# A change to a kernel

A Trainium2 kernel in Tile. Each change is traced through the code before it is run; then its result is given, and at the end why.

## The inputs

From the reference program:

~~~python
D_MODEL = 1024
BATCH = 1
SEQ = 2048
DEPTH = 1
GRID_W = 64
CTX_LEN = 256
N_MIXERS = 2
N_A_LAYERS = (DEPTH + N_MIXERS - 1) // N_MIXERS
N_B_LAYERS = DEPTH // N_MIXERS
EPS = 1e-6
HG_EXPAND = 128
HG_HEADS = D_MODEL // HG_EXPAND
HG_DK = HG_EXPAND
HG_DV = D_MODEL // HG_HEADS
HG_F = HG_HEADS * HG_DK
CHUNK = 64
D_RNN = D_MODEL
LRU_BLOCKS = 4
LRU_BW = D_RNN // LRU_BLOCKS
LRU_CONV_W = 4
LRU_C = 8.0
D_FF = 2816
FFN_CONV_W = 3
kernel_name = "hybrid_hgrn2_rglru_convffn_prefix_dit"
_drawn_inputs = setup_inputs
def setup_inputs(seed: int = 0) -> dict:
    key = jax.random.key(seed)
    ks = iter(jax.random.split(key, 32))
    nrm = lambda shape, s: jax.random.normal(next(ks), shape, jnp.float32) * s
    D = D_MODEL
    a0 = jax.random.uniform(next(ks), (N_B_LAYERS, 2, D_RNN), jnp.float32, 0.9, 0.999)
    sig = a0 ** (1.0 / LRU_C)
    lam = jnp.log(sig) - jnp.log1p(-sig)
    return {
        "x": nrm((BATCH, SEQ, D), 1.0),
        "c": nrm((BATCH, D), 1.0),
        "ctx": nrm((BATCH, CTX_LEN, D), 1.0),
        "c_ctx": nrm((D,), 1.0),
        "w_ada": nrm((DEPTH, D, 6 * D), D ** -0.5),
        "b_ada": nrm((DEPTH, 6 * D), 0.02),
        "norm_g": 1.0 + nrm((DEPTH, 2, D), 0.02),
        "hg_w_in": nrm((N_A_LAYERS, D, 5 * D), D ** -0.5),
        "hg_lb_logits": nrm((N_A_LAYERS + 1, 2, HG_F), 0.1),
        "hg_gnorm": 1.0 + nrm((N_A_LAYERS, HG_DV), 0.02),
        "hg_w_out": nrm((N_A_LAYERS, D, D), D ** -0.5),
        "lru_w_in": nrm((N_B_LAYERS, D, 2 * D_RNN), D ** -0.5),
        "lru_conv_w": nrm((N_B_LAYERS, LRU_CONV_W, D_RNN), LRU_CONV_W ** -0.5),
        "lru_conv_b": nrm((N_B_LAYERS, D_RNN), 0.02),
        "lru_wa": nrm((N_B_LAYERS, 2, LRU_BLOCKS, LRU_BW, LRU_BW), LRU_BW ** -0.5),
        "lru_ba": nrm((N_B_LAYERS, 2, D_RNN), 0.02),
        "lru_wx": nrm((N_B_LAYERS, 2, LRU_BLOCKS, LRU_BW, LRU_BW), LRU_BW ** -0.5),
        "lru_bx": nrm((N_B_LAYERS, 2, D_RNN), 0.02),
        "lru_lambda": lam,
        "lru_w_out": nrm((N_B_LAYERS, D_RNN, D), D_RNN ** -0.5),
        "ffn_w_up": nrm((DEPTH, D, 2 * D_FF), D ** -0.5),
        "ffn_conv_w": nrm((DEPTH, FFN_CONV_W, 2 * D_FF), FFN_CONV_W ** -0.5),
        "ffn_conv_b": nrm((DEPTH, 2 * D_FF), 0.02),
        "ffn_w_down": nrm((DEPTH, D_FF, D), D_FF ** -0.5),
        "final_g": 1.0 + nrm((D,), 0.02),
    }
def setup_inputs(seed=0):
    import zlib
    import numpy as np
    out = dict(_drawn_inputs(seed))
    spreads = {}
    factors = {'ctx': 8.0,
     'c_ctx': 6.804,
     'norm_g': 3.368,
     'hg_lb_logits': 8.0,
     'hg_gnorm': 4.748,
     'ffn_conv_b': 5.261,
     'final_g': 2.82}
    for name, (base, spread) in spreads.items():
        noise = np.random.default_rng([zlib.crc32(name.encode()), seed]).standard_normal(out[name].shape)
        drawn = base * np.exp(spread * noise) if base else spread * noise
        out[name] = __import__('jax').numpy.asarray(drawn.astype(out[name].dtype))
    for name, factor in factors.items():
        out[name] = (out[name] * factor).astype(out[name].dtype)
    return out
~~~

## The kernel

This version passes the check below. Parts that the changes do not touch are left out, as marked.

~~~python
import numpy as np
from contextlib import ExitStack
import concourse.bass as bass
import concourse.tile as tile
import concourse.bacc as bacc
from concourse import mybir
from concourse.bass_utils import run_bass_kernel_spmd
F32 = mybir.dt.float32
F32R = mybir.dt.float32r
BF16 = mybir.dt.bfloat16
U32 = mybir.dt.uint32
AF = mybir.ActivationFunctionType
OP = mybir.AluOpType
# ... lines 14 to 16 left out
D = 1024
T = 2048
TC = 256
NH = 8
KT = 8
NT = T // 128
# ... lines 23 to 25 left out
HALF = T // 2
# ... lines 27 to 36 left out
NSC = 3
NS = 12
# ... lines 39 to 48 left out
def body(ctx, tc, a, out):
    nc = tc.nc
    pe, act, dve, pool, sp = nc.tensor, nc.scalar, nc.vector, nc.gpsimd, nc.sync
    cst = ctx.enter_context(tc.tile_pool(name="cst", bufs=1))
    dr = ctx.enter_context(tc.tile_pool(name="dr", bufs=1, space=DRAM))
    m_rows = [dr.tile([1, D], F32, name=f"m_row{i}") for i in range(4)]
    stash = [dr.tile([128, 2, NH, 2, 128], F32, name=f"stash{i}") for i in range(NT)]
# ... lines 56 to 58 left out
    ident = cst.tile([128, 128], F32, name="ident")
# ... lines 60 to 63 left out
        return cst.tile(list(shape), dt, name=name)
# ... lines 65 to 69 left out
    def split(h, l, src):
        act.activation(h, src, AF.Copy)
# ... lines 72 to 78 left out
    decb = small("decb", (128, NH, NT))
    def pool_(stack, name, bufs=1, **kw):
        return stack.enter_context(tc.tile_pool(name=name, bufs=bufs, reuse_waits="tile", **kw))
    def is_late(h, t):
        return h == NH - 1 and t == NT - 1
    def transpose4(xt, g, psp, tag, bufs):
        tp = psp.tile([128, 4, 128], F32, name="tp", tag=tag, bufs=bufs)
        for j in range(4):
            k = g * 4 + j
            pe.transpose(tp[:, j, :], xt[:, k * 128:(k + 1) * 128], ident)
        return tp
    def transpose_mod(xt, hm, g, psp, A, B, tag, bufs, on_act):
        modulate(transpose4(xt, g, psp, tag, bufs), hm, g, A, B, on_act)
    def modulate(tp, hm, g, A, B, on_act):
        for j in range(4):
            k = g * 4 + j
            if on_act:
                act.activation(hm[:, k, :], tp[:, j, :], AF.Identity, bias=B[:, k:k + 1],
                               scale=A[:, k:k + 1])
            else:
                dve.tensor_scalar(hm[:, k, :], tp[:, j, :], A[:, k:k + 1], B[:, k:k + 1],
# ... lines 100 to 103 left out
    Sf = hp.tile([128, NH, 128], F32, name="Sf")
    Sb = hp.tile([128, NH, 128], F32, name="Sb")
    late = Sf[:, 0:4]
# ... lines 107 to 110 left out
    fix = pool_(c1, "fix")
# ... lines 112 to 121 left out
    class Hidden:
        def __init__(self, u, unit, xp, ps, x=None):
            self.u, self.unit, self.xp, self.ps, self.x = u, unit, xp, ps, x
            self.sq = []
            self.nc = 128 * sum(t < 0 for t in GROUPS[unit // 3][unit % 3])
        def load(self):
            if self.x is None:
                self.x = self.xp.tile([128, KT, UN], F32, name="xT", tag="xT")
            sp.dma_start(self.x, a["xt"][self.unit])
        def squares(self, g):
            if not self.sq:
                parts.pop(("l", self.u), None)
                self.sq.append(place(PLACE["l", self.u], [128, KT, UN], F32, "sq"))
            ks = slice(g * 4, g * 4 + 4)
            act.activation(self.sq[0][:, ks], self.x[:, ks], AF.Square)
        def sums(self, i):
# ... lines 138 to 140 left out
        def scales(self):
# ... lines 142 to 144 left out
        def total(self):
            self.zs = z = self.ps.tile([128, NSC, 2], F32, name="zs", tag="tr")
            for s in range(NSC):
                pe.matmul(z[:, s], self.sq[0][:, 0, s * 128:(s + 1) * 128], ones[:, 0:2],
                          start=True, stop=True)
        def root(self):
            rs = self.xp.tile([128, NSC], F32, name="rsx", tag="rsx", bufs=2)
            rms_scale(rs, self.zs[:, :, 0], NSC, D)
            self.rs = rs
        def spread0(self):
            self.dg = self.xp.tile([128, NSC, 128], F32, name="dg", tag="dg")
            diag(self.dg, self.rs)
        def spread(self):
            z = self.ps.tile([128, 1, UN], F32, name="zr", tag="tr")
# ... lines 159 to 163 left out
        def modulate(self, k):
            for m, c in ((1, slice(0, self.nc)), (0, slice(self.nc, UN))):
# ... lines 166 to 169 left out
        def high(self, ks):
            act.activation(part("h", self.u)[:, ks], self.x[:, ks], AF.Copy)
# ... lines 172 to 174 left out
        def pairs(self):
            def pair(k):
                self.modulate(k)
                self.modulate(k + 1)
                self.high(slice(k, k + 2))
                self.low(slice(k, k + 2))
            return [lambda k=k: pair(k) for k in range(0, KT, 2)]
        def steps(self):
            return [lambda: (self.load(), self.squares(0), self.squares(1)),
                    lambda: [self.sums(i) for i in range(3)], self.scales,
                    lambda: (self.spread(), self.scaled(0), self.scaled(1))] + self.pairs()
    def diag(dst, w):
        n = w.shape[-1]
        dve.tensor_tensor(dst, ident.rearrange("p (o n) -> p o n", o=1).to_broadcast([128, n, 128]),
# ... lines 189 to 193 left out
    def head_tiles():
        feat = [tuple(wp.tile([128, KT, 128], F32R, name=n, tag=n) for n in ("wh", "wl"))
                for _ in range(2)]
        return feat, *[wp.tile([128, KT, 384], F32R, name=n, tag=n, bufs=1) for n in ("vh", "vl")]
# ... lines 198 to 207 left out
    def begin(xp, ps):
# ... lines 209 to 211 left out
        silv = sil.rearrange("p (two k) -> p k two", two=2)
        hid = [Hidden(u, u, xp, ps, x) for u, x in
               enumerate((place(5, [128, KT, UN], F32, "xT"), place(4, [128, KT, UN], F32, "xT"),
# ... lines 215 to 225 left out
        def high_w(ty):
            raws[ty] = raws[ty].rearrange("p (k n) -> p k n", k=KT)
            act.activation(type_parts(w, ty)[0], raws[ty], AF.Copy)
# ... lines 229 to 231 left out
        hid[0].load()
# ... lines 233 to 237 left out
        hid[1].load()
# ... lines 239 to 245 left out
        e2 = p0.tile([128, 2, 16], F32, name="e2")
        eb = p0.tile([128, 32], F32, name="eb")
        pool.memset(eb, float(np.e))
        bp = p0.tile([128, 8], F32, name="bp")
        acc = p0.tile([128, 2, 8], F32, name="dot")
# ... lines 251 to 257 stand in the diff
            qs = slice(q * 4, q * 4 + 4)
            diag(dgs[:, qs], sil[:, qs])
        def spread_s(q):
            qs = slice(q * 4, q * 4 + 4)
            pe.matmul(spread[q], ones, dgs[:, qs].rearrange("p s n -> p (s n)"),
                      start=True, stop=True)
        def copy_s(q):
            act.activation(silrow[:, q // 2, q % 2 * 512:(q % 2 + 1) * 512], spread[q], AF.Copy)
# ... lines 266 to 269 left out
            pool.tensor_tensor(e2f, eb, e2f, OP.pow)
            dve.scalar_tensor_tensor(bp, vec[:, V_BA + 8:V_BA + 16], 1.0, ng, OP.add, OP.mult)
        def bounds2():
            dve.tensor_tensor(mx, e2[:, 0], e2[:, 1], OP.add)
            dve.reciprocal(mx, mx)
# ... lines 275 to 281 stand in the diff
                          start=k == 0, stop=k == KT - 1)
            return z[:, :, 0]
        def dot(j, m):
            junk = xp.tile([128, D], F32, name="junk", tag="acc")
            dve.scalar_tensor_tensor(junk, blocks[j, 1], 1.0, silrow[:, m], OP.mult, OP.mult,
# ... lines 287 to 298 left out
        def gates(k):
            if not zs:
                zs.extend(ps.tile([128, UN], F32, name="z", tag="pj", bufs=3) for _ in range(2))
# ... lines 302 to 308 left out
        steps = {"lb": bounds, "lb2": bounds2}
        for q in range(4):
            for n, f in (("diag", diag_s), ("sr", spread_s), ("src", copy_s)):
                steps[f"{n}{q}"] = lambda f=f, q=q: f(q)
        for u, x in enumerate(hid[:2]):
            for i, n in enumerate(("sa", "sb", "sc")):
                steps[f"{n}{u}"] = lambda x=x, i=i: x.sums(i)
            for n, f in (("tot", x.total), ("rs", x.root), ("dg", x.spread0), ("spr", x.spread)):
                steps[f"{n}{u}"] = f
            for i in range(2):
                steps[f"sq{u}{i}"] = lambda x=x, i=i: x.squares(i)
                steps[f"u{u}{i}"] = lambda x=x, i=i: x.scaled(i)
        for j in range(KT):
            for i, n in enumerate("ab"):
                steps[f"dt{j}{n}"] = lambda j=j, i=i: dot(j, i)
            one = slice(j, j + 1)
            for n, f in (("pb", lambda j: ada(j, 0)), ("pa", lambda j: ada(j, 1)), ("B", shift),
                         ("A", scale), ("hm", hid[0].modulate), ("g", gates)):
                steps[f"{n}{j}"] = lambda j=j, f=f: f(j)
            steps[f"hi{j}"] = lambda s=one: hid[0].high(s)
            steps[f"lo{j}"] = lambda s=one: hid[0].low(s)
        for ty in range(5):
            steps[f"wh{ty}"] = lambda ty=ty: high_w(ty)
            steps[f"wl{ty}"] = lambda ty=ty: low_w(ty)
        for q in range(4):
            two = slice(2 * q, 2 * q + 2)
            steps[f"h1m{q}"] = lambda q=q: [hid[1].modulate(2 * q + i) for i in range(2)]
            steps[f"h1h{q}"] = lambda s=two: hid[1].high(s)
            steps[f"h1l{q}"] = lambda s=two: hid[1].low(s)
        for n in ORDER:
            steps[n]()
        return w, zs, hid
# ... lines 341 to 346 left out
    def w_out_part(v, k):
        if (v, k) not in wos:
# ... lines 349 to 355 left out
            wos.update({key: w[:, i] for i, key in enumerate(keys)})
        return wos[v, k]
    rest_of_wo = []
    def mixer_scan():
        xp = pool_(c1, "xp", side="right")
        ps = pool_(c1, "ps", space=PSUM)
        with tc.manual_schedule():
            head0, begun, hid = begin(xp, ps)
        c0.close()
        gp = pool_(c1, "gp", side="right")
# ... lines 366 to 371 left out
        def mask(name):
            m = fix.tile([128, 4, 32], F32, name=name)
# ... lines 374 to 393 left out
        pool.affine_select(out=my[:, 1::2], in_=my[:, 1::2], pattern=[[64, 2], [1, 32]],
                           compare_op=OP.is_ge, fill=0.0, base=32, channel_multiplier=-1)
        mxu = mx.rearrange("p a b -> p (a b)").bitcast(U32)
        myu = by_two(my).bitcast(U32)
        d1 = fix.tile([128, NS, SEG], BF16, name="d1")
# ... lines 399 to 423 stand in the diff
            lat = slice(g0, NS)
            nq = UN - 32 * g0
            vh, vl = part("h", u), part("l", u)
            slot = count["F"] % 2
            count["F"] += 1
            F = Fs[slot]
            n_todo = len(todo)
            def fill(m=1):
                done[0] += m
                while todo and (n_todo - len(todo)) * pace < done[0] * n_todo:
                    todo.pop(0)()
            done = [0]
            for d in range(2):
                if begun:
                    z = begun[d]
                else:
                    z = ps.tile([128, UN], F32, name="z", tag="pj", bufs=3)
                    mm3(z, *feat[d], vh, vl)
                zv = z.rearrange("p (c t) -> p c t", t=32)
                act.activation(F[:, d, :, 1:SEG], zv if d else zv[:, :, 31::-1], AF.Sigmoid)
# ... lines 444 to 449 stand in the diff
            def values(s, n):
                z = ps.tile([128, n], F32, name="z", tag="pj", bufs=3)
# ... lines 452 to 473 stand in the diff
                qz = ps.tile([128, nq], F32, name="z", tag="pj", bufs=3)
                mm3(qz, wvh[:, :, 256:384], wvl[:, :, 256:384], vh, vl)
            act.activation(q, qz, AF.Sigmoid)
            dve.tensor_tensor(q, qz, q, OP.mult)
            if not s0:
                fill(2)
            S = gp.tile([128, 2, NS, SEG], F32, name="S", tag="S")
            for d in range(2):
                dve.tensor_tensor_scan(S[:, d].rearrange("p c t -> p (c t)"),
                                       F[:, d].rearrange("p c t -> p (c t)"),
                                       d1.rearrange("p c t -> p (c t)"), 0.0, OP.mult, OP.max)
            ke = gp.tile([128, 2, NS, 32], F32, name="ke", tag="ke", bufs=2)
# ... lines 486 to 488 left out
            for d in range(2):
                Fr = F[:, d, lat].rearrange("p c t -> p (c t)")[:, ::-1]
                dr_ = d1[:, lat].rearrange("p c t -> p (c t)")[:, ::-1]
                dve.tensor_tensor_scan(Fr, Fr, dr_, 1.0, OP.mult, OP.max)
            rt = gp.tile([128, 2, NS], F32, name="rt", tag="rt", bufs=2)
            dve.reciprocal(rt[:, :, lat], S[:, :, lat, 32])
            qp = gp.tile([128, 3, NS, 32], F32, name="qp", tag="qp", bufs=2)
            qv = q.rearrange("p (c t) -> p c t", t=32)
            dve.tensor_tensor(qp[:, 0, lat], qv, F[:, 0, lat, 32:0:-1], OP.mult)
            dve.tensor_tensor(qp[:, 1, lat], qv, F[:, 1, lat, 1:SEG], OP.mult)
            tot = S[:, :, :, 32].rearrange("p d (s g) -> p d s g", g=4)
            TB, TX = TBs[slot], TXs[slot]
            sd = gp.tile([128, 2, NSC], F32, name="sd", tag="sd", bufs=2)
# ... lines 502 to 505 left out
            pool.tensor_tensor(sd, pre[:, :, :, 3], tot[:, :, :, 3], OP.mult)
# ... lines 507 to 509 left out
            pool.tensor_copy(decb[:, h, tiles[s0]:tiles[-1] + 1], sd[:, 1, s0:])
# ... lines 511 to 514 left out
            def scaled(dst, src, w):
                w = w[..., None].to_broadcast(list(w.shape) + [32])
                dve.tensor_tensor(dst, src, w, OP.mult)
            def seg(x):
                return x.rearrange("p (s g) t -> p s g t", g=4)[:, s0:]
            TBf = TB.rearrange("p r s g -> p r (s g)")
            kd = gp.tile([128, 2, NS, 32], F32, name="kd", tag="kd")
            scaled(kd, ke, TBf[:, 1:3])
            qi = gp.tile([128, 2, NS, 32], F32, name="qi", tag="qi", bufs=2)
            scaled(qi[:, :, lat], qp[:, 0:2, lat], TBf[:, 0:4:3, lat])
            far = seg(qp[:, 2])
            scaled(far[:, :, 0::2], seg(qp[:, 1])[:, :, 0:2], TX[:, s0:, 0::2])
            scaled(far[:, :, 1::2], seg(qp[:, 0])[:, :, 2:4], TX[:, s0:, 1::2])
            def walk(x, *ap):
                return bass.AP(tensor=x.tensor, offset=x.offset, ap=[list(x.ap[0]), *ap])
            def every_other(x, n, odd):
                return walk(x[:, 0, g0 + odd], [(NS + 1 - 2 * odd) * n, 2],
                             [2 * n, (NS - g0) // 2], [1, n])
            kx = gp.tile([128, NS, 32], F32, name="kx", tag="kx", bufs=2)
            act.activation(kx[:, g0:].rearrange("p (a c) t -> p c a t", c=2),
                           every_other(ke, 32, 0), AF.Copy)
            for x, odd in ((ke, 1), (qp, 0)):
# ... lines 537 to 577 stand in the diff
                dve.copy_predicated(by_two(af.rearrange("p (a b) -> p a b", b=32)), myu,
# ... lines 579 to 621 stand in the diff
                c = i * D
                for k in range(KT):
                    raw = rawp.tile([128, D], F32, name="raw", tag="raw")
                    sp.dma_start(raw, a["w_ada"][k * 128:(k + 1) * 128, c:c + D])
                    if k == 0:
# ... lines 627 to 632 left out
                for n in range(2):
                    z = ps.tile([1, 512], F32, name="z", tag="pj", bufs=3)
                    pe.matmul(z, ones[:, 0:1], acc[:, n * 512:(n + 1) * 512], start=True, stop=True)
                    act.activation(row[:, n * 512:(n + 1) * 512], z, AF.Copy)
                sp.dma_start(m_rows[i], row)
                yield
        def gate1():
            g1 = xp.tile([128, D], F32, name="g1", tag="xT")
            gate_row(g1, 0, 2 * D)
            g1s.append(g1)
        def out_weight(k):
# ... lines 644 to 648 left out
            else:
                rest_of_wo.append(raw)
        def last_tile():
            t, ko, rows = NT - 1, {}, gp.tile([128, 2, NS], F32, name="rt", tag="rt", bufs=2)
            parts_ = ((0, slice(0, 4)), (1, slice(4, NH - 1)))
            ois, n = {}, lambda hs: slice(0, hs.stop - hs.start)
            ss, rs = rows[:, 0, 0:NH - 1], rows[:, 1, 0:NH - 1]
            def load():
                for p, hs in parts_:
                    for i, tag in enumerate(("wh", "wl")):
                        ko[i, p] = wp.tile([128, 4, 2, 128], F32, name="ko", tag=tag)
                        sp.dma_start(ko[i, p][:, n(hs)], stash[t][:, i, hs])
            def inter():
                for p, hs in parts_:
                    oi = ois[p] = ps.tile([128, 4, 128], F32, name="oi", tag="pj", bufs=3)
                    for h in range(hs.start, hs.stop):
                        pe.matmul(oi[:, h % 4], ko[0, p][:, h % 4, 1], Sb[:, h], start=True, stop=True)
                    o = ko[1, p][:, n(hs), 0]
                    dve.tensor_tensor(o, o, oi[:, n(hs)], OP.add)
                    act.activation(oi[:, n(hs)], o, AF.Square)
            def norms():
                for p, hs in parts_:
                    dve.tensor_reduce(ss[:, hs], ois[p][:, n(hs)], AX.X, OP.add)
                rms_scale(rs, ss, NH - 1, 128)
            def gated(p, hs):
                for h in range(hs.start, hs.stop):
                    o = ko[1, p][:, h % 4]
                    dve.scalar_tensor_tensor(o[:, 0], o[:, 0], rs[:, h:h + 1], o[:, 1],
                                             OP.mult, OP.mult)
            def states(p, hs):
                for h in range(hs.start, hs.stop):
                    dve.scalar_tensor_tensor(Sb[:, h], Sb[:, h], decb[:, h, t:t + 1],
                                             ko[0, p][:, h % 4, 0], OP.mult, OP.add)
            def turn(p, hs):
                tp = ps.tile([128, 4, 128], F32, name="tp", tag="pj", bufs=3)
                for h in range(hs.start, hs.stop):
                    pe.transpose(tp[:, h % 4], ko[1, p][:, h % 4, 0], ident)
                split(gh0[:, hs], gl0[:, hs], tp[:, n(hs)])
            return ([load, inter, norms] + [lambda a=a, f=f: f(*a) for f in (gated, turn, states)
# ... lines 688 to 694 stand in the diff
                if g == h == 0:
                    w = head0
                else:
# ... lines 698 to 705 stand in the diff
                    if h > 0 and steps < 16 * (g + 1):
# ... lines 707 to 723 stand in the diff
    gh0, gl0 = g_tiles(hp)
    mixer_scan()
    c1.close()
    A2, B2 = small("A2"), small("B2")
    sh2, sc2 = small("sh2"), small("sc2")
# ... lines 729 to 735 left out
    RIGHT = ("B11", "T2", "T1", "T3", "B21", "B22", "T4")
# ... lines 737 to 762 left out
    class Pair:
        def __init__(self, half, c):
            self.half, self.c, self.w = half, c, {}
        def load(self, p):
            self.raw = []
            for b in (self.c, NFF + self.c):
                r = p.tile([128, 2, 4, 128], F32, name="raw", tag="raw", bufs=4)
                sp.dma_start(r.rearrange("p i k n -> p (i k n)"), a["w_up"][b])
                self.raw.append(r)
        def sums(self, p, e):
# ... lines 773 to 791 left out
    begun = []
    first_pairs = [Pair(1, q) for q in range(2)]
    fa, fr, fp = [ctx.enter_context(ExitStack()) for _ in range(3)]
    def mixer_out(c3):
# ... lines 796 to 798 left out
        wk = pool_(c4, "wk", 2)
        wk2 = pool_(c5, "wk2", 2)
        ps = pool_(c3, "ps2", 2, space=PSUM)
        wo7 = wk.tile([128, D], F32R, name="wo7", tag="wo7", bufs=1)
        wos["l", KT - 1] = wo7
        def load_stash(i, t):
            ko = wk2.tile([128, NH, 2, 128], F32, name=("kq", "og")[i], tag=("kq", "og")[i])
            for hs in ((slice(0, NH),) if t < NT - 3 else (slice(0, NH - 1), slice(NH - 1, NH))):
                sp.dma_start(ko[:, hs], stash[t][:, i, hs])
            return ko
        kqs, gts = {}, {}
        def heads(t, between=()):
            if t:
                kqs[t - 1] = load_stash(0, t - 1)
            kq, og = kqs.pop(t), gts.pop(t)
            between = list(between)
            ss = wk.tile([128, NH], F32, name="ss8", tag="ss8")
            rs = wk.tile([128, NH], F32, name="rs8", tag="rs8")
            q4s = [slice(q4 * 4, (q4 + 1) * 4) for q4 in range(2)]
            ois = []
            for hs in q4s:
                oi = ps.tile([128, 4, 128], F32, name="oi", tag="oi")
                for j in range(4):
                    h = hs.start + j
                    pe.matmul(oi[:, j], kq[:, h, 1], Sb[:, h], start=True, stop=True)
                ois.append(oi)
            for hs, oi in zip(q4s, ois):
                o = og[:, hs, 0]
                dve.tensor_tensor(o, o, oi, OP.add)
                if between:
                    between.pop(0)()
                act.activation(oi, o, AF.Square)
            for h in range(NH):
                dve.scalar_tensor_tensor(Sb[:, h], Sb[:, h], decb[:, h, t:t + 1],
                                         kq[:, h, 0], OP.mult, OP.add)
            for hs, oi in zip(q4s, ois):
                dve.tensor_reduce(ss[:, hs], oi, AX.X, OP.add)
            if between:
                between.pop(0)()
            rms_scale(rs, ss, NH, 128)
            for h in range(NH):
# ... lines 840 to 842 left out
        def heads_T(og):
            turns.append(0)
            gh, gl = g_tiles(wk if len(turns) % 2 else hp)
            for q4 in range(2):
                hs = slice(q4 * 4, (q4 + 1) * 4)
                tp = ps.tile([128, 4, 128], F32, name="tp", tag="tr", bufs=4)
                for j in range(4):
                    pe.transpose(tp[:, j], og[:, q4 * 4 + j, 0], ident)
                split(gh[:, hs], gl[:, hs], tp)
            return gh, gl
        def residual(n, lat, gh, gl, between=()):
            cs = slice(n * 512, (n + 1) * 512)
# ... lines 855 to 882 left out
        def turned(xn, between=lambda: None):
            hm = wn.tile([128, KT, 128], F32, name="hm", tag="hm", bufs=3)
            tps = [transpose4(xn, g, ps, "tr", 4) for g in range(2)]
# ... lines 886 to 889 left out
        def norm2(t, hm):
            a, b = hm[:, 0:4], hm[:, 4:8]
            if t % 2:
# ... lines 893 to 896 left out
                odd.append(hm)
                return
            hm1 = odd.pop()
            a1, b1 = hm1[:, 0:4], hm1[:, 4:8]
            dve.tensor_tensor(a1, a1, a, OP.subtract)
            dve.tensor_tensor(b1, b1, a1, OP.subtract)
            put("B11", t, a)
            put("B21", t, b)
            put("T1", t, a1)
            put("T2", t, b1)
            dve.tensor_tensor(b, b, b1, OP.subtract)
            put("T4", t, b)
        turns = []
        h7 = NH - 1
        kqs[NT - 2] = load_stash(0, NT - 2)
        gts[NT - 2] = load_stash(1, NT - 2)
        lat = wn.tile([128, D], F32, name="lat", tag="lat")
        sp.dma_start(lat, a["x"][(NT - 1) * 128:NT * 128])
        with tc.manual_schedule(engines={pe.engine}):
            oi = ps.tile([128, 128], F32, name="oi", tag="oi")
            pe.matmul(oi, late[:, 3], Sb[:, h7], start=True, stop=True)
            o = late[:, 0]
            ss, rs = [wk.tile([128, NH], F32, name=n, tag=n)[:, 0:1] for n in ("ss8", "rs8")]
            dve.tensor_tensor(o, o, oi, OP.add)
            act.activation(oi, o, AF.Square)
            dve.scalar_tensor_tensor(Sb[:, h7], Sb[:, h7], decb[:, h7, NT - 1:NT], late[:, 2],
# ... lines 923 to 925 left out
            dve.scalar_tensor_tensor(o, o, rs, late[:, 1], OP.mult, OP.mult)
            ogs = []
            def turn7():
                tp = ps.tile([128, 128], F32, name="tp", tag="tr", bufs=4)
                pe.transpose(tp, o, ident)
                split(gh0[:, h7], gl0[:, h7], tp)
            dve.tensor_tensor(wo7, rest_of_wo[1], wos["h", h7].bitcast(F32), OP.subtract)
            residual(0, lat, gh0, gl0, (lambda: ogs.append(heads(NT - 2)), lambda: None, turn7))
            residual(1, lat, gh0, gl0)
            gs = [heads_T(ogs.pop())]
        gts[NT - 3] = load_stash(1, NT - 3)
        sp.dma_start(conv[:, 0:V_CN], a["conv"])
        ogs.append(heads(NT - 3))
        gts[NT - 4] = load_stash(1, NT - 4)
        sp.dma_start(lat_d[NT - 1], lat)
        prev = lat
        for t in range(NT - 2, -1, -1):
            lat = wn.tile([128, D], F32, name="lat", tag="lat")
            sp.dma_start(lat, a["x"][t * 128:(t + 1) * 128])
            if t:
                xn = wn.tile([128, D], F32, name="xn", tag="xn", bufs=1)
                steps = norm_steps(prev, xn)
            if t > 1:
                ogs.append(heads(t - 2, steps))
            elif t:
                for f in steps:
# ... lines 952 to 954 left out
            if ogs:
                gs.append(heads_T(ogs.pop(0)))
            if t == 1:
# ... lines 958 to 963 left out
                for q, p in enumerate(first_pairs):
# ... lines 965 to 980 left out
            elif t:
                nxt = []
                def begin_last():
                    nxt.append(wn.tile([128, D], F32, name="xn", tag="xn", bufs=1))
# ... lines 985 to 988 left out
                for q, p in enumerate(first_pairs):
# ... lines 990 to 1004 left out
        with tc.manual_schedule(engines={pe.engine}):
# ... lines 1006 to 1012 left out
            for q in range(2):
# ... lines 1014 to 1016 left out
                act.activation(u2, z, AF.Copy)
                al.append((z, u2))
# ... lines 1019 to 1035 left out
    ps = pool_(fp, "psa", 2, space=PSUM)
# ... lines 1037 to 1042 left out
    class Middle:
# ... lines 1044 to 1070 left out
        def out(self):
# ... lines 1072 to 1076 left out
            vt = v[:, 0:HALF].rearrange("p (j i n) -> p i j n", i=2, n=128)
# ... lines 1078 to 1090 left out
    todo = []
    for half in (1, 0):
        for s in range(NFF // 2):
            pairs = [Pair(half, 2 * s + q) for q in range(2)]
            order = RIGHT
            if half == 1 and s == 0:
                pairs = first_pairs
                order = ("T1", "B22", "T3", "T4")
# ... lines 1099 to 1131 left out
    bank = {}
# ... lines 1133 to 1135 left out
    def prepare(g):
        if g >= len(todo):
            return
        half, s, n, q, pairs = todo[g]
# ... lines 1140 to 1150 left out
    def up_step(g):
        half, s, n, q, pairs = todo[g]
# ... lines 1153 to 1214 left out
    ps = pool_(fb, "psb", 8, space=PSUM)
# ... lines 1216 to 1221 left out
    sums = mk.tile([128, 2, NT], F32, name="sums")
# ... lines 1223 to 1225 left out
    st = {}
# ... lines 1227 to 1439 left out
~~~

## The check

Each version is built for the chip and then run in the instruction-level simulator with its race detector on. The run must end, and the outputs must be finite and agree with the reference within bounds. A version can fail by a data race, a semaphore race, a deadlock, NaN or inf, wrong values, a read of memory that it has not written, or a refusal by the build. The simulator fills memory that was never written with NaN and refuses most reads of bytes that still belong to an earlier tile. Tile gives a tile its slot at its first write; tiles of one tag take their slots in the order in which the code first writes them, while other ready work may be reordered; a deadlock over slots is found when the kernel is built. The race detector takes semaphore waits and drains, with what follows from them, as order. Queue order serves between TensorE's matmuls and transposes, except in the row-tile case below; on another engine it does not order a compute instruction's write after an earlier compute instruction's read, whatever the distance. It also counts as data races, when nothing orders them, two engines on one PSUM bank and 32-partition quadrant, reads included; two matmuls from different row tiles of one tiling mode into one bank and quadrant; and two Pool instructions in which different Q7 cores both read or both write the same 16 partitions, the cores being counted from each operand's start partition. A wait on an engine's compute instruction covers its earlier compute instructions. Most reads of SBUF or PSUM bytes last written under another tensor's name are refused, padding included.

## Change 1, to the kernel above

~~~diff
--- before.py
+++ after.py
@@ -251,7 +251,7 @@
         dgs = place(2, [128, 16, 128], F32, "dgs")
         silrow = xp.tile([128, 2, D], F32, name="silrow", tag="xT")
         spread = [ps.tile([128, 512], F32, name="z", tag=t, bufs=n)
-                  for t, n in (("pj", 3), ("pj", 3), ("pj", 3), ("o", 1))]
+                  for t, n in (("pj", 3), ("pj", 3), ("pj", 3), ("kv", 1))]
         ng = vec[:, V_NG:V_NG + 8]
         e2f = e2.rearrange("p a b -> p (a b)")
         def diag_s(q):
@@ -275,7 +275,7 @@
             dve.tensor_tensor(lb, e2[:, 0], mx, OP.mult)
             dve.tensor_tensor(oml, e2[:, 1], mx, OP.mult)
         def by_pe(j, i):
-            z = ps.tile([128, 2, 64], F32, name="z", tag="sc", bufs=2)
+            z = ps.tile([128, 2, 64], F32, name="z", tag="sc", bufs=3)
             b = blocks.pop((j, i)).rearrange("p (k n) -> p k n", k=KT)
             for k in range(KT):
                 pe.matmul(z, b[:, k], silv[:, k, :, None].to_broadcast([128, 2, 64]),
@@ -399,25 +399,22 @@
         pool.memset(d1, 0.0)
         pool.memset(d1[:, :, 0:1], 1.0)
         Fs = [fix.tile([128, 2, NS, SEG], F32, name=f"F{i}") for i in range(2)]
-        ABs = [[fix.tile([128, 128], F32, name=f"AB{i}{d}") for d in range(2)] for i in range(2)]
+        ABs = [[fix.tile([128, 128], F32, name=f"AB{i}{d}") for d in range(2)] for i in range(NSC)]
         TBs = [fix.tile([128, 4, NSC, 4], F32, name=f"TB{i}") for i in range(2)]
         TXs = [fix.tile([128, NSC, 4], F32, name=f"TX{i}") for i in range(2)]
         for i in range(2):
             pool.memset(Fs[i], 1.0)
             pool.memset(TBs[i], 1.0)
-            for d in range(2):
-                pool.memset(ABs[i][d], 0.0)
-        count = {"F": 0, "A": 0}
-        def with_h(todo, hid):
-            a0, a1, b0, a2, b1, b2 = todo
-            load, sums, scales, spread, *pairs = hid.steps()
-            return [load, a0, a1, sums, b0, scales, a2, b1, b2, spread] + pairs
+        for pair in ABs:
+            for m in pair:
+                pool.memset(m, 0.0)
+        count = {"F": 0}
         def mm3(o, sh, sl, mh, ml):
             for k in range(KT):
                 pe.matmul(o, sh[:, k], mh[:, k], start=k == 0, stop=False)
                 pe.matmul(o, sh[:, k], ml[:, k], start=False, stop=False)
                 pe.matmul(o, sl[:, k], mh[:, k], start=False, stop=k == KT - 1)
-        def unit(h, w, u, tiles, todo, begun=None, pace=6):
+        def unit(h, w, u, tiles, section, todo, begun=None, pace=6, keep=True):
             feat, wvh, wvl = w
             s0 = sum(t < 0 for t in tiles)
             g0 = 4 * s0
@@ -444,6 +441,9 @@
                 j = d * NH + h
                 dve.tensor_scalar(F[:, d, :, 1:SEG], F[:, d, :, 1:SEG],
                                   oml[:, j:j + 1], lb[:, j:j + 1], OP.mult, OP.add)
+                if d:
+                    for f in section:
+                        f()
                 fill(1 + d)
             v = gp.tile([128, NSC, 128], F32, name="v", tag="v", bufs=2)
             sts, qts = {}, {}
@@ -452,22 +452,31 @@
                 c = slice(s * 128, (s + 1) * 128)
                 mm3(z, vh[:, :, c], vl[:, :, c], wvh[:, :, 0:n], wvl[:, :, 0:n])
                 if n > 256:
-                    qt = gp.tile([128, 128], F32, name="qt", tag="at", bufs=2)
+                    qt = gp.tile([128, 128], F32, name="qt", tag="qt", bufs=1)
                     act.activation(qt, z[:, 256:], AF.Copy)
                     qts[s] = qt
                 act.activation(v[:, s], z[:, 0:128], AF.Copy)
                 st = late
                 if not is_late(h, tiles[s]):
-                    st = gp.tile([128, 3, 128], F32, name="st", tag="st", bufs=4)
+                    st = gp.tile([128, 3, 128], F32, name="st", tag="st", bufs=6)
                 act.activation(st[:, 1], z[:, 128:256], AF.Sigmoid)
                 dve.tensor_tensor(st[:, 1], z[:, 128:256], st[:, 1], OP.mult)
                 sts[s] = st
+            def ctx_values():
+                z = ps.tile([128, s0, 128], F32, name="z", tag="pj", bufs=3)
+                mm3(z, wvh[:, :, 0:128], wvl[:, :, 0:128], vh[:, :, 0:s0 * 128],
+                    vl[:, :, 0:s0 * 128])
+                vt = gp.tile([128, s0, 128], F32, name="vt", tag="kt", bufs=3)
+                act.activation(vt, z, AF.Copy)
+                return vt
             q = gp.tile([128, nq], F32, name="q", tag="q", bufs=2)
             if s0:
                 qz = ps.tile([128, nq], F32, name="qz", tag="tr")
                 for s in range(s0, NSC):
                     values(s, 384)
                     fill(1)
+                vt = ctx_values()
+                for s in range(s0, NSC):
                     pe.transpose(qz[:, (s - s0) * 128:(s - s0 + 1) * 128], qts[s], ident)
                 fill(1)
             else:
@@ -537,41 +546,44 @@
                 w = every_other(rt[..., None], 1, odd).to_broadcast([128, 2, (NS - g0) // 2, 32])
                 x = every_other(x, 32, odd)
                 dve.tensor_tensor(x, x, w, OP.mult)
-            if s0:
-                z = ps.tile([128, s0, 128], F32, name="z", tag="pj", bufs=3)
-                mm3(z, wvh[:, :, 0:128], wvl[:, :, 0:128], vh[:, :, 0:s0 * 128],
-                    vl[:, :, 0:s0 * 128])
-                vt = gp.tile([128, s0, 128], F32, name="vt", tag="kt", bufs=3)
-                act.activation(vt, z, AF.Copy)
-                z = ps.tile([128, s0, 128], F32, name="z", tag="pj", bufs=3)
-                for s in range(s0):
-                    pe.transpose(z[:, s], vt[:, s], ident)
-                act.activation(v[:, 0:s0], z, AF.Copy)
-            else:
+            if not s0:
                 for s in range(NSC):
                     values(s, 256)
                     fill(1)
             fill(len(todo))
-            kvb, kts, ats = [], {}, {}
-            def part_a(s):
+            kts, ats, before = [], {}, {}
+            def ways(s):
+                return [d for d in range(2) if tiles[s] != (NT - 1, 0)[d]]
+            def part_t():
+                if s0:
+                    z = ps.tile([128, s0, 128], F32, name="z", tag="pj", bufs=3)
+                    for s in range(s0):
+                        pe.transpose(z[:, s], vt[:, s], ident)
+                    act.activation(v[:, 0:s0], z, AF.Copy)
+                two = ps.tile([128, 2, 2, 128], F32, name="tr", tag="tr")
+                one = ps.tile([128, 2, 128], F32, name="tr", tag="kv")
+                for s, tr in enumerate((two[:, 0], two[:, 1], one)):
+                    for d in ways(s):
+                        pe.transpose(tr[:, d], kd[:, d, 4 * s:4 * s + 4], ident)
+                    kt = gp.tile([128, 2, 128], F32, name="kt", tag="kt", bufs=3)
+                    ds = slice(ways(s)[0], ways(s)[-1] + 1)
+                    act.activation(kt[:, ds], tr[:, ds], AF.Copy)
+                    kts.append(kt)
+                for s in range(s0, NSC):
+                    qb = qi[:, 1, 4 * s:4 * s + 4].rearrange("p g t -> p (g t)")
+                    if is_late(h, tiles[s]):
+                        pool.tensor_copy(late[:, 3], qb)
+                    else:
+                        sp.dma_start(stash[tiles[s]][:, 0, h, 1], qb)
+            def part_s(s, sc):
                 g4 = slice(4 * s, 4 * s + 4)
-                tr = ps.tile([128, 2, 128], F32, name="tr", tag="tr")
-                for d in range(2):
-                    pe.transpose(tr[:, d], kd[:, d, g4], ident)
-                kt = gp.tile([128, 2, 128], F32, name="kt", tag="kt", bufs=3)
-                act.activation(kt, tr, AF.Copy)
-                kts[s] = kt
-                if s < s0:
-                    return
-                sc = ps.tile([128, 3, 128], F32, name="sc", tag="sc", bufs=2)
                 zig = [[64, 2], [(NS + 1) * 32, 2], [1, 32]]
                 pe.matmul(sc[:, 0], kx[:, g4], walk(qp[:, 0, 4 * s], *zig), start=True, stop=True)
                 for d in (1, 0):
                     qx = walk(qp[:, d, 4 * s + 1 - d], [(2 - d) * NS * 32, 2], [64, 2], [1, 32])
                     pe.matmul(sc[:, 2 - d], ke[:, d, g4], qx, start=True, stop=True)
-                at = gp.tile([128, 128], F32, name="at", tag="at", bufs=2)
-                af, ab = ABs[count["A"] % 2]
-                count["A"] += 1
+                at = gp.tile([128, 128], F32, name="at", tag="at", bufs=3)
+                af, ab = ABs[s]
                 act.activation(af[64:128, 0:64], sc[64:128, 1, 64:128], AF.Copy)
                 act.activation(af[0:64, 64:128], sc[0:64, 2, 64:128], AF.Copy)
                 dve.copy_predicated(ab, mxu, sc[:, 0])
@@ -579,43 +591,59 @@
                                     sc[:, 1:3, 0:64].rearrange("p c (a b) -> p c a b", b=32))
                 dve.tensor_tensor(at, af, ab, OP.add)
                 ats[s] = at
-            def part_b(s):
-                g4 = slice(4 * s, 4 * s + 4)
-                kt = kts[s]
-                kv = ps.tile([128, 2, 128], F32, name="kv", tag="kv")
-                for d in range(2):
-                    pe.matmul(kv[:, d], kt[:, d], v[:, s], start=True, stop=True)
-                if s < s0:
-                    kb = gp.tile([128, 3, 128], F32, name="kb", tag="st", bufs=4)
-                    act.activation(kb[:, 0], kv[:, 1], AF.Copy)
-                    kvb.append(kb[:, 0])
-                    if s == 0:
-                        dve.tensor_copy(Sf[:, h], kv[:, 0])
+            def part_k():
+                two = ps.tile([128, 2, 2, 128], F32, name="kv", tag="tr")
+                one = ps.tile([128, 2, 128], F32, name="kv", tag="kv")
+                kvs = two[:, 0], two[:, 1], one
+                for s, kv in enumerate(kvs):
+                    for d in ways(s):
+                        pe.matmul(kv[:, d], kts[s][:, d], v[:, s], start=True, stop=True)
+                if s0:
+                    kb = gp.tile([128, s0, 128], F32, name="kb", tag="st", bufs=6)
+                    for s in range(s0):
+                        act.activation(kb[:, s], kvs[s][:, 1], AF.Copy)
+                    dve.scalar_tensor_tensor(Sb[:, h], kb[:, 1], sd[:, 1, 0:1], kb[:, 0],
+                                             OP.mult, OP.add)
+                for s, (t, kv) in enumerate(zip(tiles, kvs)):
+                    if s >= s0 and t:
+                        act.activation(sts[s][:, 2], kv[:, 1], AF.Copy)
+                        if not is_late(h, t):
+                            q_ = act if h == NH - 1 and t > NT - 4 else sp
+                            q_.dma_start(stash[t][:, 0, h, 0], sts[s][:, 2])
+                    before[s] = forward.get(h)
+                    if t == NT - 1:
+                        continue
+                    S_ = Sf[:, h]
+                    if s < NSC - 1 or keep:
+                        S_ = gp.tile([128, 128], F32, name="Sx", tag="Sx", bufs=4)
+                    if before[s] is None:
+                        dve.tensor_copy(S_, kv[:, 0])
                     else:
-                        dve.scalar_tensor_tensor(Sf[:, h], Sf[:, h], sd[:, 0, s:s + 1], kv[:, 0],
+                        dve.scalar_tensor_tensor(S_, before[s], sd[:, 0, s:s + 1], kv[:, 0],
                                                  OP.mult, OP.add)
-                        dve.scalar_tensor_tensor(Sb[:, h], kvb[1], sd[:, 1, 0:1], kvb[0],
-                                                 OP.mult, OP.add)
-                    return
-                st = sts[s]
-                o = ps.tile([128, 128], F32, name="o", tag="o")
-                pe.matmul(o, qi[:, 0, g4], Sf[:, h], start=True, stop=False)
+                    forward[h] = S_
+            def part_o(s, o):
+                pe.matmul(o, qi[:, 0, 4 * s:4 * s + 4], before[s], start=True, stop=False)
                 pe.matmul(o, ats[s], v[:, s], start=False, stop=True)
+                t, st = tiles[s], sts[s]
                 act.activation(st[:, 0], o, AF.Copy)
-                act.activation(st[:, 2], kv[:, 1], AF.Copy)
-                dve.scalar_tensor_tensor(Sf[:, h], Sf[:, h], sd[:, 0, s:s + 1], kv[:, 0],
-                                         OP.mult, OP.add)
-                t = tiles[s]
-                if is_late(h, t):
-                    pool.tensor_copy(st[:, 3], qi[:, 1, g4].rearrange("p g t -> p (g t)"))
-                    return
-                last = h == NH - 1 and t > NT - 4
-                q_ = act if last else sp
-                q_.dma_start(stash[t][:, 1, h], st[:, 0:2])
-                q_.dma_start(stash[t][:, 0, h, 0], st[:, 2])
-                sp.dma_start(stash[t][:, 0, h, 1], qi[:, 1, g4].rearrange("p g t -> p (g t)"))
-            order = ((part_a, 0), (part_a, 1), (part_b, 0), (part_a, 2), (part_b, 1), (part_b, 2))
-            return [lambda f=f, s=s: f(s) for f, s in order]
+                if not is_late(h, t):
+                    q_ = act if h == NH - 1 and t > NT - 4 else sp
+                    q_.dma_start(stash[t][:, 1, h], st[:, 0:2])
+            lats = range(s0, NSC)
+            return part_t, [(s, part_s) for s in lats], part_k, [(s, part_o) for s in lats]
+        def section(outs, turn=None, scores=(), values=None):
+            banks = {}
+            def bank(s):
+                if s not in banks:
+                    banks[s] = ps.tile([128, 4, 128], F32, name="sc", tag="sc", bufs=3)
+                return banks[s]
+            steps = [lambda s=s, f=f: f(s, bank(s)[:, 3]) for s, f in outs]
+            if turn:
+                steps.append(turn)
+                steps += [lambda s=s, f=f: f(s, bank(s)) for s, f in scores]
+                steps.append(values)
+            return steps
         def ada_rest():
             for i in range(4):
                 acc = xp.tile([128, D], F32, name="acc", tag="acc")
@@ -688,7 +716,7 @@
                                             for a in parts_])
         g1s = []
         rest = ada_rest()
-        todo = []
+        todo, outs, last_outs, waiting, forward = [], (), (), (), {}
         steps = 0
         for g, units in enumerate(GROUPS):
             for h in range(NH):
@@ -698,8 +726,11 @@
                     w = load_head(h)
                 for u, tiles in enumerate(units):
                     pace = 8 if (g, h) == (0, NH - 1) and u or (g, h, u) == (1, 0, 0) else 6
-                    todo = list(unit(h, w, u, tiles, todo, begun, pace))
-                    begun = None
+                    parts_now = unit(h, w, u, tiles, section(outs, *waiting), todo, begun, pace,
+                                     u < len(units) - 1)
+                    todo, begun = [], None
+                    outs = last_outs
+                    *waiting, last_outs = parts_now
                     if g == 1 and h == NH - 1 and u == 1:
                         more = last_tile()
                         todo += more[:3]
@@ -707,17 +738,18 @@
                         next(rest, None)
                         steps += 1
                     if g == h == u == 0:
-                        todo = with_h(todo, hid[2])
+                        todo += hid[2].steps()
                     if g == 0 and h == NH - 1:
-                        todo = with_h(todo, Hidden(u, 3 + u, xp, ps))
+                        todo += Hidden(u, 3 + u, xp, ps).steps()
                     if g == 1 and h == NH - 1:
                         if u == 0:
                             todo.append(gate1)
                         for j, k in enumerate(range(3 * u, min(3 * u + 3, KT))):
                             todo.insert(len(todo) if u < 2 else j,
                                         lambda k=k: out_weight(k))
-        k = len(todo) - 6
-        for f in more[3:5] + todo[:k + 2] + more[5:7] + todo[k + 2:] + more[7:]:
+        now = section(outs, *waiting)
+        for f in (more[3:5] + todo + now[:4] + more[5:7] + now[4:] + section(last_outs)
+                  + more[7:]):
             f()
         split(w_out_part("h", KT - 2), w_out_part("l", KT - 2), rest_of_wo[0])
         act.activation(w_out_part("h", KT - 1), rest_of_wo[1], AF.Copy)
~~~

### Trace

1. Hunks in order.
 - `spread` takes PSUM tag "kv" instead of "o".
 - `by_pe` uses tag "sc" with bufs=3.
 - `ABs` grows to NSC pairs; `with_h` goes; `unit` gains `section` and `keep`.
 - `section` is run after the second sigmoid and scale of F.
 - `values`: `qt` gets its own tag and "st" has 6 slots; `ctx_values` moves the context values earlier.
 - `part_a`/`part_b` become `part_t`, `part_s`, `part_k`, `part_o`, with the forward state in "Sx" tiles and `forward`.
 - `section` shares one "sc" bank between scores and outputs.
 - The driver keeps `outs`, `waiting`, `last_outs`; the tail flushes them.

2. PSUM banks. The old tags were pj 3, sc 2, tr 1, kv 1, o 1, which is 8. The new ones are pj 3, sc 3, tr 1, kv 1, again 8. `[128, 4, 128]` and `[128, 2, 2, 128]` in F32 are both 2048 B, one bank each. The left-out lines could hold another user of "o"; none is printed.

3. Driver rotation. On the first trip `outs=()` and `waiting=()`, so `section` is empty. After it `waiting=[part_t, scores, part_k]` of unit 0 and `last_outs` holds unit 0's outs. Trip 1 runs t, s, k of unit 0. Trip 2 runs the outs of unit 0, then t, s, k of unit 1. At the end `now` has 3 outs of the last-but-one unit, turn, 3 scores and values, 8 steps, and `section(last_outs)` follows. No unit is dropped.

4. Does any operand's slot get reused before its delayed reader? The section of trip n+2 comes before `v = gp.tile(...)` and `qi = gp.tile(...)` are written in that trip, so `v` and `qi` with bufs=2 cover units n and n+1. `kd`, which names no bufs, is read by `part_t` of unit n in trip n+1, ahead of `scaled(kd, ...)`. `ke`, `kx`, `qp` and `sd` have two slots and are last read in trip n+1. `at` has 3 slots, and the outs read all three before `part_s` writes the next. These lifetimes fit.

5. "Sx", bufs=4. Taking the context unit as 0: it makes S0, S1, S2. Unit 1 keeps S2 as `before[0]` and makes a, b, c: four live. By then unit 0's outs have read S1. Unit 2 makes d, e after unit 1's outs have read S2, a, b, and ends in `Sf[:, h]` since `keep` is false. In the second group `forward[h]` begins at `Sf[:, h]`, then the middle unit holds c, d, e, f. Four slots suffice and no wait runs backwards.

6. "st", bufs=6. Two units of three hold 6. The outs of unit n are issued in trip n+2 before its `values` asks for three more. `kb`, of two 128-blocks, joins after a one-tile context unit, so the count is 1 + 1 + 3 = 5. It closes on the slot count.

7. Shared "sc" banks. Could `start=True` of a score clear an open output group? `part_o` for that bank issues start, then `stop=True`, before any score because `steps` lists all outs first. The clear in PSUM then hits a finished sum, and the Trainium skill's PSUM page says only bits are cleared, not data. ACT reading `bank(s)[:, 3]` while PE writes `[:, 0]` is one bank of one tensor, and dependency tracking by bank orders it.

8. "tr" and "kv" in `part_t`, then `part_k`. `two` and `one` of the transposes are copied to `kt` before the product tiles of the same tags are first written. In a context unit `qz` also takes "tr", first written after the section has finished. `ctx_values` writes `vt` under tag "kt", three slots: the three old kts were last read in the section already issued; the next section reads `vt` before a third new `kt` is needed. No cycle appears.

9. Partial writes in `part_t` and `part_k`. `ways(s)` leaves out d=0 at tile 15 and d=1 at tile 0. For tile 0 `ds = slice(0, 1)`, so the unwritten half of `tr` is not read, and `kv[:, 1]` is skipped by `if s >= s0 and t:`. For tile 15 `continue` skips `kv[:, 0]`. Inside `unit` these are consistent.

10. But that guard also covers a DRAM write. Who writes `stash[0][:, 0, h, 0]` now? The removed code had `q_.dma_start(stash[t][:, 0, h, 0], st[:, 2])` for every late-free tile, 0 included. The new `q_.dma_start(stash[t][:, 0, h, 0], sts[s][:, 2])` stands under `and t`, so it is skipped for t=0. `part_t` writes only `stash[0][:, 0, h, 1]`; `part_o` writes only `stash[0][:, 1, h]`. No printed line writes that block for any of the 8 heads.

11. Is the block read? `heads(1)` runs `if t: kqs[t - 1] = load_stash(0, t - 1)`, thus `load_stash(0, 0)`. Since 0 < NT - 3, its only slice is `slice(0, NH)`, and `sp.dma_start(ko[:, hs], stash[t][:, i, hs])` copies `[128, 8, 2, 128]`, both inner blocks. The loop reaches t=2 and calls `heads(t - 2, steps)`, that is `heads(0)`. There `dve.scalar_tensor_tensor(Sb[:, h], Sb[:, h], decb[:, h, t:t + 1], kq[:, h, 0], ...)` runs for every h with no test on t. So DMA and VectorE both take bytes that were never written, filled with NaN. The new `Sb` after tile 0 feeds no printed output, so numbers at the outputs would survive; the read itself remains.

12. Remaining places. Stash of tile 15 is written for d=1, as `ways` keeps it; the last tile of head 7 goes to `late`, with `late[:, 3]` written by Pool from SBUF, which is legal. `late` aliases `Sf[:, 0:4]`, whose last readers were outs of the first heads of the second group, long issued. `load` in `last_tile` now runs at the first fill of head 7's last unit; head 6's last outs were issued one trip earlier. SBUF grows by 2·1536 (st) + 512 (qt) + 512 (at) + 2048 (Sx) + 1024 (ABs) = 7168 B per partition; the total cannot be formed from the printed lines.

13. Weighing. The rotation, slots and banks hold on the printed lines. The one certain fault on every schedule is the unwritten block of `stash[0]`, loaded by `load_stash(0, 0)` and consumed in `heads(0)`. It should be met as a read of memory never written; it could be reported instead as NaN on the way. A lack of SBUF space is possible but cannot be shown. The forecast is a failure at that read.

Verdict before the run: it reads memory that it has not written, or goes out of bounds (chance of passing: 17 in 100).

### Result

The version produced NaN or inf.

~~~text
NonfiniteError: stash0_64 has 131072 nan elements, 50%
~~~

## Trying a fix

Steps 10 and 11 found it. In `stash0_64`, 131072 is 128 · 8 · 128, the skipped block, and 50% its share of the 262144 elements that `load_stash(0, 0)` reads. The repair drops that read and the unused state update, keeping the skipped product.

~~~diff
--- before.py
+++ after.py
@@ -837,5 +837,6 @@
             ko = wk2.tile([128, NH, 2, 128], F32, name=("kq", "og")[i], tag=("kq", "og")[i])
             for hs in ((slice(0, NH),) if t < NT - 3 else (slice(0, NH - 1), slice(NH - 1, NH))):
-                sp.dma_start(ko[:, hs], stash[t][:, i, hs])
+                bs = slice(0 if i or t else 1, 2)
+                sp.dma_start(ko[:, hs, bs], stash[t][:, i, hs, bs])
             return ko
         kqs, gts = {}, {}
@@ -861,5 +862,5 @@
                     between.pop(0)()
                 act.activation(oi, o, AF.Square)
-            for h in range(NH):
+            for h in range(NH if t else 0):
                 dve.scalar_tensor_tensor(Sb[:, h], Sb[:, h], decb[:, h, t:t + 1],
                                          kq[:, h, 0], OP.mult, OP.add)
~~~

For tile 0 the load takes only block 1, which `part_t` writes, and the matmuls of `heads(0)` read only `kq[:, h, 1]`. No printed line uses `Sb` after `heads(0)`. Tile 15 keeps d=1, so its stash is full. No slot or space is added. The risk is a second fault that the stopped run hid, such as a race or a wrong sum, or a later use of `Sb` in left-out lines; a pass is likely. Chance of passing: 83 in 100.

The patched version passed the check.

The run confirms that `stash0_64` no longer stops the check and that no second fault was hidden; it was not run on a chip. The patch cures the fault, adds no wait and gives up no part of the change. The hunks were not tested singly. The forecast's "so its stash is full" is false for head 7: that block goes to `late`, and `last_tile` loads heads 0 to 6.

## Why change 1 failed

The rule comes from the check: memory that was never written holds NaN, so a load that covers it fails whatever later becomes of the value. The first kernel's load lines were the same; its store into inner block 0, which had no `and t` test, covered tile 0.

On a chip, stale bytes would enter only `Sb` after `heads(0)` has used it. The patched version omits that update and still agrees, so likely only the checker objects.

The trace in hindsight. The cause was reached, in steps 10 and 11. Step 13 misnamed the report: "It should be met as a read of memory never written". The run gave a NonfiniteError, the reading that step 13 had kept as second. Recounted, these numbers hold: eight PSUM banks, four "Sx" tiles, five "st" slots in the context case, eight steps in `now`, and 7168 B of growth.

Steps 3, 5 and 6 rest partly on the left-out `GROUPS`. The one slot of `kd` in step 4 follows from printed lines: `gp = pool_(c1, "gp", side="right")` takes the default `bufs=1` of `pool_`. The open doubt of step 12 over space, and that of step 2 over another user of "o", are settled: the patched version keeps these allocations, builds and passes.

To carry over. When a change skips a store because its value is dead, check every load that copies a wider block over that region, and every instruction that still consumes it, at the skipped index.
